# A change to a kernel

A Trainium2 kernel in raw Bass. Each change is traced through the code before it is run; then its result is given, and at the end why.

## The inputs

From the reference program:

~~~python
D_MODEL = 1024
BATCH = 1
SEQ = 256
DEPTH = 1
GRID_W = 64
CTX_LEN = 256
N_BRANCH = 3
D_BR = D_MODEL // 2
HY_ORDER = 2
HY_BANDS = 16
HY_POS_DIM = 1 + 2 * HY_BANDS
HY_FILTER_HID = 64
HY_DECAY_SLOW = 3.07
HY_DECAY_FAST = 15.35
FN_GROUPS = 4
FN_GROUP_W = D_BR // FN_GROUPS
ML_HEADS = 4
ML_HD = D_BR // ML_HEADS
ML_CHUNK = 128
ML_FGATE_LO = 3.0
ML_FGATE_HI = 6.0
P_HY = 3 * D_BR
P_FN = D_BR
P_ML = 4 * D_BR
P_MLG = 4 * ML_HEADS
P_GATE = N_BRANCH * D_MODEL
OFF_FN = P_HY
OFF_ML = OFF_FN + P_FN
OFF_MLG = OFF_ML + P_ML
OFF_GATE = OFF_MLG + P_MLG
P_TOT = OFF_GATE + P_GATE
MOE_GROUPS = 4
MOE_PER_GROUP = 4
MOE_EXPERTS = MOE_GROUPS * MOE_PER_GROUP
MOE_TOPK = 2
EXPERT_HID = D_MODEL // 4
EPS = 1e-6
DEPTH_2 = 4
HEAD_DIM = 64
ROT_DIM = HEAD_DIM // 4
ROPE_THETA = 500000.0
N_MIXERS = 3
A_HEADS = D_MODEL // HEAD_DIM
A_KV_HEADS = 4
A_WINDOW = 128
WIN_BLK = 128
B_HEADS = D_MODEL // HEAD_DIM
B_GROUPS = ((128, 1), (512, 4), (2048, 16))
MOBA_BLOCK = 256
NEG = -1e30
def setup_inputs(seed=0):
    out = dict(first_inputs(seed))
    for name, value in second_inputs(seed + 1).items():
        if name != "x":
            out[name + "_2"] = value
    return out
def setup_inputs(seed=0):
    import zlib
    import numpy as np
    out = dict(_drawn_inputs(seed))
    spreads = {}
    factors = {'ctx': 2.785,
     'norm1_w': 4.104,
     'norm2_w': 7.248,
     'hy_conv_b': 2.965,
     'hy_f_b1': 2.986,
     'hy_f_freq': 4.635,
     'ml_conv_b': 64.0,
     'ml_norm_w': 84.175,
     'moe_rg_b': 64.0,
     'moe_re_b': 49.858,
     'a_b_qkv_2': 7.484,
     'a_sinks_2': 8.0,
     'a_b_o_2': 3.163}
    for name, (base, spread) in spreads.items():
        noise = np.random.default_rng([zlib.crc32(name.encode()), seed]).standard_normal(out[name].shape)
        drawn = base * np.exp(spread * noise) if base else spread * noise
        out[name] = __import__('jax').numpy.asarray(drawn.astype(out[name].dtype))
    for name, factor in factors.items():
        out[name] = (out[name] * factor).astype(out[name].dtype)
    return out
~~~

## The kernel

This version passes the check below. Parts that the changes do not touch are left out, as marked.

~~~python
from contextlib import ExitStack
import numpy as np
import concourse.bass as bass
from concourse import mybir
F32 = mybir.dt.float32
F32R = mybir.dt.float32r
I32 = mybir.dt.int32
ACT = mybir.ActivationFunctionType
ALU = mybir.AluOpType
AX = mybir.AxisListType.X
P = 128
D = 1024
KT = D // P
T = 256
TT = T // P
DB = 512
BT = DB // P
MLH = 4
EXPERTS = 16
HD = 64
HEADS = 16
FF = 2816
NFF = FF // T
LAYERS = 4
KINDS = (0, 1, 2, 0)
GROUPS = {0: 1, 1: 3, 2: 1}
MASK_OF = {0: (0,), 1: (1, 2, 3), 2: (4,)}
ALPHA = (2 * LAYERS) ** 0.25
NEG = -1e30
UNIT = KT * P
CHUNK = 4
NCHUNK = 3
NRAW = CHUNK * NCHUNK
NSPLIT = 3
EPS_RMS = 1e-6
EPS_LN = 1e-5
TWO_PI = 2 * np.pi
VECS = [("c", 16), ("ada_b", 48), ("norm1_w", 8), ("norm2_w", 8), ("norm_f_w", 8), ("b_in", 52),
# ... lines 39 to 44 left out
NVEC = _n
ROWS = [("b_v", DB), ("b_gates", 16), ("b_route", 20), ("a_bv", 2 * T)]
# ... lines 47 to 50 left out
NROW = _n
CONSTS = [("ident", P), ("flip", P), ("rot", P), ("fn_c", 2 * P), ("freq", 1), ("tcol", 2), ("drop0", 2)]
# ... lines 53 to 56 left out
NCONST = _n
# ... lines 58 to 61 left out
    def ffn(what, n):
        for i in range(n + 1):
            if i < n:
                for part in ("gate0", "up0", "gate1", "up1"):
                    yield what, i, part
            if i:
                for part in ("down0", "down1"):
                    yield what, i - 1, part
    units += list(ffn("expert", EXPERTS))
    for layer, kind in enumerate(KINDS):
# ... lines 72 to 80 left out
def build_program(nc, a, out):
# ... lines 82 to 87 left out
    with ExitStack() as ctx:
        def sb(name, shape, dt=F32):
            return ctx.enter_context(nc.sbuf_tensor(name, shape, dt))
        def pb(name, shape):
            return ctx.enter_context(nc.psum_tensor(name, shape, F32))
        def alias(name, shape, base, offset, dt=F32R):
            return nc.alloc_sbuf_tensor_at(name, shape, dt, offset=base + 4 * offset)
# ... lines 95 to 110 left out
        ropes = sb("ropes", [P, 2, T])
# ... lines 112 to 125 left out
        ident = consts[:, COFF["ident"]:COFF["ident"] + P]
        flip = consts[:, COFF["flip"]:COFF["flip"] + P]
        rot = consts[:, COFF["rot"]:COFF["rot"] + P]
        fn_c = consts[:, COFF["fn_c"]:COFF["fn_c"] + 2 * P]
        def vec(name, i=0):
            return vecs[:, VOFF[name] + i:VOFF[name] + i + 1]
        def row(name, lo, n):
            return rows[0:1, ROFF[name] + lo:ROFF[name] + lo + n]
        pg = [pb(f"pg{i}", [P, 512]) for i in range(2)]
        pd = pb("pd", [P, 4, 512])
        pm = [pb(f"pm{i}", [P, 512]) for i in range(2)]
# ... lines 137 to 187 left out
        otl = alias("otl", [P, KT, T], rs_at, 0)
# ... lines 189 to 191 left out
        qr = ar[:, 4616:6152].rearrange("p (g m t) -> p g m t", g=3, m=2)
        kr = ar[:, 6152:7688].rearrange("p (g m t) -> p g m t", g=3, m=2)
        vt = ar[:, 7688:10760].rearrange("p (n g s c) -> p n g s c", n=2, g=3, s=2)
        pt = ar[:, 10760:11528].rearrange("p (n k) -> p n k", n=2)
        raw = ar[:, 11528:12552].rearrange("p (n m t) -> p n m t", n=2, m=2)
        rt = ar[:, 12552:13576].rearrange("p (n m t) -> p n m t", n=2, m=2)
        osb = ar[:, 13576:14088].rearrange("p (q h d) -> p q h d", q=2, h=4)
# ... lines 199 to 203 left out
        def S(name):
            if name not in sems:
                sems[name] = ctx.enter_context(nc.semaphore(name))
            return sems[name]
        for name in SEMAPHORES:
            S(name)
        landed = [ctx.enter_context(nc.semaphore(f"chunk{i}_landed")) for i in range(NCHUNK)]
        def await_chunk(eng, c):
            eng.wait_ge(landed[c % NCHUNK], 16 * (c // NCHUNK + 1))
        def chunk_units(c):
            lo = CHUNK * (c % NCHUNK)
            return ring[:, lo:lo + CHUNK, :].rearrange("p b (k c) -> p b k c", c=P)
# ... lines 216 to 259 left out
        def _(pe):
            held = [""]
            def mm(dst, lhs, rhs, start, stop, skip=False):
                ins = nc.tensor.matmul(dst, lhs, rhs, start=start, stop=stop, skip_group_check=skip)
                if held[0] == "two_used":
                    ins.then_inc(S("unit_used"), 2)
                    held[0] = ""
                elif held[0]:
                    ins.then_inc(S(held[0]), 1)
                    held[0] = ""
                return ins
            def use(c):
                await_chunk(pe, c)
                return chunk_units(c)
            def used(what="chunk_used"):
                assert not held[0]
                held[0] = what
            at = [split0]
            def unit(k_tiles=KT):
                n = at[0]
                at[0] += 1
                pe.wait_ge(S("low_done"), n - split0 + 1)
                w = wsplit[:, (n - split0) % NSPLIT, :, :]
                return [w[:, i, :].rearrange("p (k c) -> p k c", k=k_tiles) for i in range(2)]
            def three_pass(dst, lhs, rhs, nk=KT, k_wait=None, more=False):
                for k in range(nk):
                    if k_wait is not None:
                        pe.wait_ge(S("x_ready"), k_wait + k + 1)
                    for i, (l, r) in enumerate(((0, 0), (0, 1), (1, 0))):
                        last = mm(dst, lhs(l, k), rhs(r, k), k == 0 and i == 0,
                                  k == nk - 1 and i == 2 and not more)
                return last
            def product(dst, lhs, rhs, nk=KT):
                for k in range(nk):
                    last = mm(dst, lhs(k), rhs(k), k == 0, k == nk - 1)
                return last
# ... lines 296 to 314 left out
            def spread_sum(dst, src):
                for k in range(KT):
                    last = mm(dst, mean_w[:, :], src(k), k == 0, k == KT - 1)
                return last
            def norm_sums(n, layer_norm):
                if layer_norm:
                    for k in range(KT):
                        pe.wait_ge(S("res_ready"), 8 * (n - 1) + k + 1)
                        last = mm(pm[0][:, 0:T], mean_w[:, :], x[:, k, :], k == 0, k == KT - 1)
                    last.then_inc(S("ln_mean"), 1)
                for k in range(KT):
                    if k % 4 == 0:
                        pe.wait_ge(S("nrm_sq"), 2 * n + k // 4 + 1)
                    last = mm(pm[1][:, 0:T], mean_w[:, :], sq1[:, k, :], k == 0, k == KT - 1)
                last.then_inc(S("nrm_var"), 1)
# ... lines 330 to 333 left out
            def bank():
                j = job[0]
                if j >= 2:
                    pe.wait_ge(S("in_out"), j - 1)
                job[0] += 1
                return pg[j % 2]
# ... lines 340 to 382 left out
            mm(pm[1][0:4, 0:P], cb[:, 5, :], ident, True, True)
            mm(pm[1][0:4, P:T], cb[:, 4, :], ident, True, True).then_inc(S("back_rows"), 1)
            pe.wait_ge(S("rb_ready"), 1)
            pe.wait_ge(S("qk_silu"), 1)
# ... lines 387 to 505 left out
            def ffn_up(u, k_wait=None):
                for m in range(2):
                    if u:
                        pe.wait_ge(S("hid_raw"), 2 * (u - 1) + m + 1)
                    for b in range(2):
                        w = unit()
                        last = three_pass(pg[m][:, b * T:(b + 1) * T], lambda i, k: w[i][:, k, :],
                                          lambda i, k: xs[:, i, k, :], k_wait=k_wait if (m, b) == (0, 0) else None)
                        if b == 0:
                            used("unit_used")
                    last.then_inc(S("up_done"), 1)
                    used("unit_used")
            def ffn_down(u, opening, closing):
                pe.wait_ge(S("hid_ready"), 2 * u + 2)
                for k in range(2):
                    w = unit(1)
                    for m in range(KT):
                        for i, (l, r) in enumerate(((0, 0), (0, 1), (1, 0))):
                            last = mm(pd[:, m // 2, (m % 2) * T:(m % 2 + 1) * T], w[l][:, 0, m * P:(m + 1) * P],
                                      hid[:, u % 2, r, k, :], opening and k == 0 and i == 0 and m % 2 == 0,
                                      closing and k == 1 and i == 2, True)
                        if closing and k == 1 and m % 2:
                            last.then_inc(S("down_done"), 1)
                    used("unit_used")
            for e in range(EXPERTS):
                ffn_up(e)
                if e == 0:
                    pe.wait_ge(S("combine"), 1)
                    for s in range(TT):
                        last = mm(pm[1][0:16, s * P:(s + 1) * P], combine[:, 16 * s:16 * s + 16], ident, True, True)
                    last.then_inc(S("combine_t"), 1)
                    pe.wait_ge(S("cmt_ready"), 1)
                    for i in range(EXPERTS):
                        if i >= 8 and i % 2 == 0:
                            pe.wait_ge(S("comb_out"), i // 2 - 3)
                        last = mm(pd[:, (i // 2) % 4, (i % 2) * T:(i % 2 + 1) * T],
                                  ident[0:16, i:i + 1].to_broadcast([16, P]), cmt[:, :], True, True)
                        if i % 2:
                            last.then_inc(S("comb_done"), 1)
# ... lines 545 to 549 left out
            def values(dst, bias=None):
                n = at[0] - split0
                at[0] += 2
                assert n % NSPLIT + 2 <= NSPLIT
                pe.wait_ge(S("low_done"), n + 2)
                w = wsplit[:, n % NSPLIT:n % NSPLIT + 2, :, :]
                for t in range(TT):
                    cols = dst[:, t * T:(t + 1) * T]
                    for k in range(KT):
                        for i, (l, r) in enumerate(((0, 0), (1, 0), (0, 1))):
                            last = mm(cols, xs[:, l, k, t * P:(t + 1) * P], w[:, :, r, k * P:(k + 1) * P],
                                      k == 0 and i == 0, k == KT - 1 and i == 2 and bias is None)
                    if bias is not None:
                        last = mm(cols, ones[0:1, :], row("a_bv", bias, T), False, True)
                last.then_inc(S("v_done"), 1)
                used("two_used")
            def attn_project(q):
                layer, quad = q // 4, q % 4
                kind = KINDS[layer]
                first_wait = 8 * (1 + 2 * layer) if quad == 0 else None
                def job(e, i, tiles, first_wait=None):
                    if e >= 2:
                        pe.wait_ge(S("raw_out"), e - 1)
                    for m in range(tiles):
                        w = unit()
                        last = three_pass(pg[i][:, m * T:(m + 1) * T], lambda i, k: w[i][:, k, :],
                                          lambda i, k: xs[:, i, k, :], k_wait=first_wait)
                        first_wait = None
                        if m < tiles - 1:
                            used("unit_used")
                    last.then_inc(S("proj_done"), 1)
                    used("unit_used")
                if q >= 2:
                    pe.wait_ge(S("o_out"), q - 1 if q % 4 else q)
                for g in range(GROUPS[kind]):
                    e = 2 * (PROJ[q] + g)
                    if kind == 0:
                        job(e, 1, 1, first_wait)
                        if quad == 0:
                            if q:
                                pe.wait_ge(S("v_out"), VJOBS[q])
                            values(pm[1], (layer // 3) * T)
                    else:
                        if first_wait is not None:
                            for k in range(KT):
                                pe.wait_ge(S("x_ready"), first_wait + k + 1)
                            first_wait = None
                        pe.wait_ge(S("v_out"), VJOBS[q] + g)
                        values(pm[1])
                        job(e, 1, 2)
                    job(e + 1, 0, 2)
                    for i in range(2):
                        pe.wait_ge(S("raw_out"), e + i + 1)
                        if e + i:
                            pe.wait_ge(S("rope_done"), e + i)
                        for m in range(1 if kind == 0 and i == 0 else 2):
                            for half in range(2):
                                c = m * T + half * P
                                last = mm(pm[0][:, c:c + P], rot, raw[:, i, m, half * P:(half + 1) * P], True, True)
                        last.then_inc(S("rot_done"), 1)
            def attn_scores(q):
                kind = KINDS[q // 4]
                pe.wait_ge(S("rope_done"), 2 * PROJ[q + 1])
                for h in range(4):
                    for g in range(GROUPS[kind]):
                        u = 4 * PROJ[q] + h * GROUPS[kind] + g
                        if u >= 2:
                            pe.wait_ge(S("masked"), u - 1)
                        if q and u - 4 * PROJ[q] < 2:
                            pe.wait_ge(S("otl_out"), q)
                        lo = HD * (h % 2)
                        kh = 0 if kind == 0 else h // 2
                        mm(pd[:, u % 2, 0:P], qr[lo:lo + HD, g, h // 2, 0:P], kr[lo:lo + HD, g, kh, 0:P], True, True)
                        mm(pd[:, u % 2, P:P + T], qr[lo:lo + HD, g, h // 2, P:T], kr[lo:lo + HD, g, kh, :],
                           True, True).then_inc(S("scored"), 1)
            def attn_values(q):
                kind = KINDS[q // 4]
                G = GROUPS[kind]
                def weigh(j):
                    h, g = j // G, j % G
                    u = 4 * PROJ[q] + j
                    pe.wait_ge(S("pt_out"), u + 1)
                    col = 0 if kind == 0 else h * HD
                    v = vt[:, 0, 0, :, (q % 4) * HD:(q % 4 + 1) * HD] if kind == 0 else vt[:, q % 2, g, :, col:col + HD]
                    mm(pg[0][:, h * HD:(h + 1) * HD], pt[:, u % 2, 0:P], v[:, 0, :], g == 0, g == G - 1)
                    mm(pg[1][:, h * HD:(h + 1) * HD], pt[:, u % 2, P:2 * P], v[:, 0, :], g == 0, False)
                    return mm(pg[1][:, h * HD:(h + 1) * HD], pt[:, u % 2, 2 * P:3 * P], v[:, 1, :], False, g == G - 1)
                pe.wait_ge(S("raw_out"), 2 * PROJ[q + 1 if q % 4 == 3 else q + 2])
                for j in range(4 * G):
                    h, g = j // G, j % G
                    u = 4 * PROJ[q] + j
                    pe.wait_ge(S("exped"), 4 * q + h + 1)
                    if u >= 2:
                        pe.wait_ge(S("pt_out"), u - 1)
                    nc.tensor.transpose(pd[:, 2 + u % 2, 0:P], s0[:, h, g * P:(g + 1) * P], ident)
                    nc.tensor.transpose(pd[:, 2 + u % 2, P:2 * P], s1[:, h, g * T:g * T + P], ident)
                    nc.tensor.transpose(pd[:, 2 + u % 2, 2 * P:3 * P], s1[:, h, g * T + P:(g + 1) * T], ident
                                        ).then_inc(S("pt_done"), 1)
                    if j:
                        weigh(j - 1)
                weigh(4 * G - 1).then_inc(S("o_done"), 1)
                pe.wait_ge(S("o_out"), q + 1)
                for i in range(4):
                    last = nc.tensor.transpose(
                        pd[:, 0, (i // 2) * T + (i % 2) * P:(i // 2) * T + (i % 2 + 1) * P],
                        osb[:, i % 2, 2 * (i // 2):2 * (i // 2) + 2, :].rearrange("p h d -> p (h d)"), ident)
                last.then_inc(S("ot_done"), 1)
            for layer, kind in enumerate(KINDS):
                q0 = 4 * layer
                attn_project(q0)
                for q in range(q0, q0 + 4):
                    attn_scores(q)
                    if q < q0 + 3:
                        attn_project(q + 1)
                    attn_values(q)
                pe.wait_ge(S("otl_out"), q0 + 4)
                for j in range(4):
                    if j >= 2:
                        pe.wait_ge(S("res_ready"), 8 * (2 + 2 * layer) + 2 * (j - 1))
                    for i in range(2):
                        w = unit()
                        last = three_pass(pg[j % 2][:, i * T:(i + 1) * T], lambda i, k: w[i][:, k, :],
                                          lambda i, k: (oth, otl)[i][:, k, :])
                        if i == 0:
                            used("unit_used")
# ... lines 675 to 685 left out
        def _(act):
            steps = [0]
            def then(ins):
                steps[0] += 1
                ins.then_inc(S("scalar_step"), 1)
                act.wait_ge(S("scalar_step"), steps[0])
# ... lines 692 to 701 left out
            at = [split0]
            def split_to(n):
                while at[0] <= min(n, len(units) - 1):
                    s = at[0]
                    c = s // CHUNK
                    await_chunk(act, c)
                    if s >= split0 + NSPLIT:
                        act.wait_ge(S("unit_used"), s - split0 - NSPLIT + 1)
                    nc.scalar.copy(wsplit[:, (s - split0) % NSPLIT, 0, :], ring[:, s % NRAW, :]
                                   ).then_inc(S("high_done"), 1)
                    at[0] += 1
            act.wait_ge(S("loaded"), 16 * NLOADS)
            act.wait_ge(S("angles"), 1)
            nc.scalar.activation(ropes[:, :, :], ropes[:, :, :], ACT.Sin).then_inc(S("rope_sin"), 1)
            act.wait_ge(S("hy_arg"), 1)
            nc.scalar.activation(hyh[:, 3, :], hyh[:, 2, :], ACT.Sin).then_inc(S("hy_sin"), 1)
# ... lines 718 to 725 left out
            def log_root(n, width):
                act.wait_ge(S("nrm_eps"), n + 1)
                then(nc.scalar.activation(nrm[:, 1, 0:width], nrm[:, 0, 0:width], ACT.Ln))
                nc.scalar.activation(nrm[:, 1, 0:width], nrm[:, 1, 0:width], ACT.Exp, scale=-0.5
                                     ).then_inc(S("nrm_log"), 1)
            log_root(0, 2 * T)
            for half in range(2):
                act.wait_ge(S("nrm_scaled"), half + 1)
                for k in range(KT):
                    h = hc[:, k, half * T:(half + 1) * T]
                    nc.scalar.activation(h, h, ACT.Identity, bias=modv[:, k, half:half + 1],
                                         scale=gain[:, k, half:half + 1]).then_inc(S("h_ready"), 1)
            act.wait_ge(S("pads_zero"), 1)
            for j in range(32):
# ... lines 740 to 851 left out
            def squares(n, src, dst, wait):
                for half in range(2):
                    act.wait_ge(*wait(half))
                    nc.scalar.activation(dst[:, 4 * half:4 * half + 4, :], src[:, 4 * half:4 * half + 4, :],
                                         ACT.Square).then_inc(S("nrm_sq"), 1)
                log_root(n, T)
            def split_source(n, src):
                for k in range(KT):
                    act.wait_ge(S("x_full"), 8 * (n - 1) + k + 1)
                    nc.scalar.copy(xs[:, 0, k, :], src[:, k, :]).then_inc(S("x_high"), 1)
            squares(1, x, sq1, lambda half: (S("res_ready"), 4 * half + 4))
            split_to(split0 + NSPLIT - 1)
            split_source(1, h1)
            act.wait_ge(S("group_diff"), 1)
            nc.scalar.activation(route[:, 40:48], route[:, 40:48], ACT.Exp).then_inc(S("group_exp"), 1)
            act.wait_ge(S("pair_diff"), 1)
            nc.scalar.activation(route[:, 100:102], route[:, 100:102], ACT.Exp).then_inc(S("pair_exp"), 1)
            split_to(split0 + 3)
            act.wait_ge(S("combine_t"), 1)
            nc.scalar.copy(cmt[:, :], pm[1][0:16, 0:T]).then_inc(S("cmt_ready"), 1)
# ... lines 872 to 875 left out
            def ffn_act(u, s0, first, final):
                e = s0 + (0 if first else 6 * (u - UFIRST[u]) - 2)
                for m in range(2):
                    split_to(e + 2 * m + 3)
                    act.wait_ge(S("up_done"), 2 * u + m + 1)
                    if u:
                        act.wait_ge(S("hid_raw"), 2 * (u - 1) + m + 1)
                    nc.scalar.activation(silu_g[:, m, :], pg[m][:, 0:T], ACT.Silu).then_inc(S("silu_done"), 1)
                    act.wait_ge(S("hid_raw"), 2 * u + m + 1)
                    nc.scalar.copy(hid[:, u % 2, 0, m, :], htmp[:, m, :]).then_inc(S("hid_high"), 1)
                if final:
                    split_to(s0 + 6 * (u - UFIRST[u] + 1) + 1)
            for e in range(EXPERTS):
                ffn_act(e, split0, e == 0, e == EXPERTS - 1)
            squares(2, x, sq1, lambda half: (S("res_ready"), 8 + 4 * half + 4))
            split_source(2, x)
            def attn_gather(q):
                layer, kind = q // 4, KINDS[q // 4]
                end = QUNIT[q] - 1
                def take_values(g):
                    act.wait_ge(S("v_done"), VJOBS[q] + g + 1)
                    nc.scalar.copy(vt[:, 0 if kind == 0 else q % 2, g, :, :],
                                   pm[1][:, :].rearrange("p (s c) -> p s c", c=T)).then_inc(S("v_out"), 1)
                for g in range(GROUPS[kind]):
                    if kind:
                        end += 2
                        split_to(end + 1)
                        take_values(g)
                    for i in range(2):
                        e = 2 * (PROJ[q] + g) + i
                        end += 1 if kind == 0 and i == 0 else 2
                        split_to(end + 1)
                        act.wait_ge(S("proj_done"), e + 1)
                        if e >= 2:
                            act.wait_ge(S("rope_done"), e - 1)
                        if kind == 0:
                            if i:
                                for m in range(2):
                                    last = nc.scalar.activation(raw[:, 1, m, :], pg[0][:, m * T:(m + 1) * T], ACT.Identity,
                                                                bias=vec("a_bq", 8 * (layer // 3) + 2 * (q % 4) + m))
                            else:
                                last = nc.scalar.activation(raw[:, 0, 0, :], pg[1][:, 0:T], ACT.Identity,
                                                            bias=vec("a_bk", 4 * (layer // 3) + q % 4))
                        else:
                            last = nc.scalar.copy(raw[:, i, :, :], pg[1 - i][:, :].rearrange("p (m t) -> p m t", t=T))
                        last.then_inc(S("raw_out"), 1)
                        if kind == 0 and i == 0 and q % 4 == 0:
                            end += 2
                            split_to(end + 1)
                            take_values(0)
                split_to(end + 3)
            def attn_exp(q):
                kind = KINDS[q // 4]
                sink = 1 if kind == 0 else 0
                w = GROUPS[kind] * P
                for h in range(4):
                    act.wait_ge(S("smax"), 4 * q + h + 1)
                    nc.scalar.activation(s0[:, h, 0:w + sink], s0[:, h, 0:w + sink], ACT.Exp,
                                         bias=smx[:, 0, 0, h:h + 1], accum_out=smx[:, 1, 0, h:h + 1])
                    nc.scalar.activation(s1[:, h, 0:2 * w + sink], s1[:, h, 0:2 * w + sink], ACT.Exp,
                                         bias=smx[:, 0, 1, h:h + 1], accum_out=smx[:, 1, 1, h:h + 1]
                                         ).then_inc(S("exped"), 1)
            def attn_turn(q):
                G = GROUPS[KINDS[q // 4]]
                for j in range(4 * G):
                    u = 4 * PROJ[q] + j
                    act.wait_ge(S("pt_done"), u + 1)
                    nc.scalar.copy(pt[:, u % 2, :], pd[:, 2 + u % 2, 0:3 * P]).then_inc(S("pt_out"), 1)
                act.wait_ge(S("ot_done"), q + 1)
                nc.scalar.copy(oth[:, 2 * (q % 4):2 * (q % 4) + 2, :],
                               pd[:, 0, :].rearrange("p (k t) -> p k t", t=T)).then_inc(S("oth_out"), 1)
            for layer in range(LAYERS):
                q0 = 4 * layer
                attn_gather(q0)
                for q in range(q0, q0 + 4):
                    attn_exp(q)
                    if q < q0 + 3:
                        attn_gather(q + 1)
                    attn_turn(q)
                if KINDS[layer] == 0:
                    for k in range(KT):
                        last = nc.scalar.activation(x[:, k, :], x[:, k, :], ACT.Identity, scale=ALPHA,
                                                    bias=vec("a_bo", 8 * (layer // 3) + k))
                    last.then_inc(S("x_biased"), 1)
                last = first[("wo", layer)] + 7
                split_to(last + 2)
                for i in range(2):
                    n = 3 + 2 * layer + i
                    squares(n, x, sq1, lambda half: (S("ln_centered"), 2 * (n - 3) + half + 1))
                    if n < 2 + 2 * LAYERS:
                        split_source(n, x)
# ... lines 967 to 970 left out
        def _(dve):
            V = nc.vector
            steps = [0]
            def then(ins):
                steps[0] += 1
                ins.then_inc(S("vector_step"), 1)
                dve.wait_ge(S("vector_step"), steps[0])
            def wrap(arg, turns):
                then(V.tensor_scalar(turns, arg, 1.0 / TWO_PI, MAGIC, ALU.mult, ALU.add))
                then(V.tensor_scalar(turns, turns, MAGIC, None, ALU.subtract))
                for part in TWO_PI_PARTS:
                    then(V.scalar_tensor_tensor(arg, turns, -part, arg, ALU.mult, ALU.add))
                then(V.tensor_scalar(arg, arg, -PI32, PI32, ALU.max, ALU.min))
            def newton(y, v, t):
                then(V.tensor_tensor(t, y, y, ALU.mult))
                then(V.tensor_tensor(t, t, v, ALU.mult))
                then(V.tensor_scalar(t, t, -0.5, 1.5, ALU.mult, ALU.add))
                then(V.tensor_tensor(y, y, t, ALU.mult))
            at = [split0]
            def split_to(n):
                while at[0] <= min(n, len(units) - 1):
                    s = at[0]
                    dve.wait_ge(S("high_done"), s - split0 + 1)
                    w = wsplit[:, (s - split0) % NSPLIT, :, :]
                    V.tensor_tensor(w[:, 1, :], ring[:, s % NRAW, :], w[:, 0, :].bitcast(F32), ALU.subtract
                                    ).then_inc(S("low_done"), 1)
                    at[0] += 1
            dve.wait_ge(S("loaded"), 16 * NLOADS)
            then(V.tensor_copy(ropes[:, 0, :], posi[:, :]))
            then(V.tensor_scalar(ropes[:, 0, :], ropes[:, 0, :], consts[:, COFF["freq"]:COFF["freq"] + 1], None, ALU.mult))
            wrap(ropes[:, 0, :], ropes[:, 1, :])
            then(V.tensor_copy(ropes[:, 1, :], ropes[:, 0, :]))
            V.tensor_scalar(ropes[:, 0, :], ropes[:, 0, :], 0.5, None, ALU.mult).then_inc(S("angles"), 1)
            for i in range(2):
                dve.wait_ge(S("hy_net"), i + 1)
# ... lines 1006 to 1021 left out
            def root(n, width, eps):
                dve.wait_ge(S("nrm_var"), n + 1)
                V.tensor_scalar(nrm[:, 0, 0:width], pm[1][:, 0:width], eps, None, ALU.add).then_inc(S("nrm_eps"), 1)
                dve.wait_ge(S("nrm_log"), n + 1)
                newton(nrm[:, 1, 0:width], nrm[:, 0, 0:width], nrm[:, 2, 0:width])
            def scale_by_root(dst, src, lo=0, tiles=KT):
                return V.tensor_tensor(dst, src, nrm[:, 1, lo:lo + T].unsqueeze(1).to_broadcast([P, tiles, T]),
                                       ALU.mult)
# ... lines 1030 to 1038 left out
                def conv_taps(c):
                    if c < 8:
                        ch = c + 4 if c < 4 else c - 4
                        return [vec("ml_conv_w", 9 * ch + i) for i in range(9)], vec("ml_conv_b", ch)
                    return [vec("hy_conv_w", 9 * (c - 8) + i) for i in range(9)], vec("hy_conv_b", c - 8)
# ... lines 1044 to 1176 left out
            def residual(m, src, scalar=None, biased=False):
                if biased:
                    ins = V.tensor_tensor(x[:, m, :], x[:, m, :], src, ALU.add)
                elif scalar is None:
                    ins = V.scalar_tensor_tensor(x[:, m, :], x[:, m, :], ALPHA, src, ALU.mult, ALU.add)
                else:
                    ins = V.scalar_tensor_tensor(x[:, m, :], src, scalar, x[:, m, :], ALU.mult, ALU.add)
                ins.then_inc(S("res_ready"), 1)
            def square_residual(jobs0, mod=None, biased=False):
                for m in range(KT):
                    dve.wait_ge(S("square_done"), jobs0 + m // 2 + 1)
                    residual(m, pg[(m // 2) % 2][:, (m % 2) * T:(m % 2 + 1) * T],
                             None if mod is None else modv[:, mod + m, 0:1], biased)
            def down_residual(done0, mod=None):
                for m in range(KT):
                    dve.wait_ge(S("down_done"), done0 + m // 2 + 1)
                    residual(m, pd[:, m // 2, (m % 2) * T:(m % 2 + 1) * T],
                             None if mod is None else modv[:, mod + m, 0:1])
            def scaled(n, dst, gains, biases=None, final=False):
                def low(k):
                    dve.wait_ge(S("x_high"), 8 * (n - 1) + k + 1)
                    V.tensor_tensor(xs[:, 1, k, :], dst[:, k, :], xs[:, 0, k, :].bitcast(F32), ALU.subtract
                                    ).then_inc(S("x_ready"), 1)
                for half in range(2):
                    sl = slice(4 * half, 4 * half + 4)
                    scale_by_root(dst[:, sl, :], x[:, sl, :], tiles=4).then_inc(S("nrm_scaled"), 1)
                    dve.wait_ge(S("nrm_scaled"), 2 * n + half + 1)
                    for k in range(4 * half, 4 * half + 4):
                        b = (None, ALU.bypass) if biases is None else (biases(k), ALU.add)
                        V.tensor_scalar(dst[:, k, :], dst[:, k, :], gains(k), b[0], ALU.mult, b[1]
                                        ).then_inc(S("x_full"), 1)
                        if k and not final:
                            low(k - 1)
                if not final:
                    low(KT - 1)
# ... lines 1212 to 1216 left out
            R = route
# ... lines 1218 to 1226 left out
            def wide(v):
                return v.unsqueeze(2).to_broadcast([P, 2, 4])
            def first_hot(dst, values, top):
                then(V.tensor_tensor(dst, values, wide(top), ALU.is_equal))
                then(V.tensor_copy(seen, dst[:, :, 0:1]))
                for j in range(1, 4):
                    then(V.tensor_scalar(free, seen, -1.0, 1.0, ALU.mult, ALU.add))
                    then(V.tensor_tensor(seen, seen, dst[:, :, j:j + 1], ALU.max))
                    then(V.tensor_tensor(dst[:, :, j:j + 1], dst[:, :, j:j + 1], free, ALU.mult))
# ... lines 1236 to 1240 left out
            for g in range(4):
                dst = ein if g == 0 else etmp
                then(V.tensor_tensor(dst, lg[:, :, 4 + 4 * g:8 + 4 * g], oh3[:, :, g:g + 1].to_broadcast([P, 2, 4]),
                                     ALU.mult))
                if g:
# ... lines 1246 to 1263 left out
            for g in range(4):
                last = V.tensor_tensor(cmb[:, :, g, :], o1, oh3[:, :, g:g + 1].to_broadcast([P, 2, 4]), ALU.mult)
            last.then_inc(S("combine"), 1)
            def ffn_hidden(u, s0, first, final, expert=None):
                e = s0 + (0 if first else 6 * (u - UFIRST[u]) - 2)
                for m in range(2):
                    split_to(e + 2 * m + 3)
                    up = pg[m][:, T:2 * T]
                    dve.wait_ge(S("silu_done"), 2 * u + m + 1)
# ... lines 1273 to 1281 left out
                if final:
                    split_to(s0 + 6 * (u - UFIRST[u] + 1) + 1)
            split_to(split0 + 3)
            dve.wait_ge(S("comb_out"), 8)
            for e in range(EXPERTS):
                ffn_hidden(e, split0, e == 0, e == EXPERTS - 1, e)
            down_residual(0, 40)
            dve.wait_ge(S("res_ready"), 16)
            root(2, T, EPS_RMS)
            scaled(2, x, lambda k: vec("norm_f_w", k))
            def attn_rotate(q):
                kind = KINDS[q // 4]
                end = QUNIT[q] - 1
                for g in range(GROUPS[kind]):
                    if kind or q % 4 == 0:
                        end += 5 if kind == 0 else 6
                    else:
                        end += 3
                    split_to(end + 1)
                    for i in range(2):
                        e = 2 * (PROJ[q] + g) + i
                        nm = 1 if kind == 0 and i == 0 else 2
                        dve.wait_ge(S("rot_done"), e + 1)
                        cos, sin = (ropes[:, j, :].unsqueeze(1).to_broadcast([P, nm, T]) for j in range(2))
                        if e:
                            dve.wait_ge(S("rope_done"), e)
                        V.tensor_tensor(rt[:, 0, 0:nm, :], raw[:, i, 0:nm, :], cos, ALU.mult)
                        then(V.tensor_tensor(rt[:, 1, 0:nm, :],
                                             pm[0][:, 0:nm * T].rearrange("p (m t) -> p m t", t=T), sin, ALU.mult))
                        dst = (kr, qr)[i][:, g, 0:nm, :]
                        V.tensor_tensor(dst, rt[:, 0, 0:nm, :], rt[:, 1, 0:nm, :], ALU.add).then_inc(S("rope_done"), 1)
                split_to(end + 3)
            def attn_mask(q):
                layer, kind = q // 4, KINDS[q // 4]
                G = GROUPS[kind]
                for h in range(4):
                    for g in range(G):
                        u = 4 * PROJ[q] + h * G + g
                        dve.wait_ge(S("scored"), u + 1)
                        mask = masks[:, MASK_OF[kind][g], :]
                        V.scalar_tensor_tensor(s0[:, h, g * P:(g + 1) * P], pd[:, u % 2, 0:P], HD ** -0.5,
                                               mask[:, 0:P], ALU.mult, ALU.add)
                        last = V.scalar_tensor_tensor(s1[:, h, g * T:(g + 1) * T], pd[:, u % 2, P:P + T], HD ** -0.5,
                                                      mask[:, P:P + T], ALU.mult, ALU.add)
                        last.then_inc(S("masked"), 1)
                    if kind == 0:
                        sink = sinks[:, 16 * (layer // 3) + 4 * (q % 4) + h:16 * (layer // 3) + 4 * (q % 4) + h + 1]
                        V.tensor_copy(s0[:, h, P:P + 1], sink)
                        then(V.tensor_copy(s1[:, h, T:T + 1], sink))
                    else:
                        dve.wait_ge(S("masked"), 4 * PROJ[q] + (h + 1) * G)
                    ext = 1 if kind == 0 else 0
                    V.tensor_reduce(smx[:, 0, 0, h:h + 1], s0[:, h, 0:G * P + ext], AX, ALU.max, negate=True)
                    V.tensor_reduce(smx[:, 0, 1, h:h + 1], s1[:, h, 0:G * T + ext], AX, ALU.max, negate=True
                                    ).then_inc(S("smax"), 1)
            def attn_finish(q):
                dve.wait_ge(S("exped"), 4 * q + 4)
                then(V.reciprocal(smx[:, 2, :, :], smx[:, 1, :, :]))
                dve.wait_ge(S("o_done"), q + 1)
                for t in range(2):
                    last = V.tensor_tensor(osb[:, t, :, :], pg[t][:, 0:4 * HD].rearrange("p (h d) -> p h d", d=HD),
                                           smx[:, 2, t, :].unsqueeze(2).to_broadcast([P, 4, HD]), ALU.mult)
                last.then_inc(S("o_out"), 1)
                dve.wait_ge(S("oth_out"), q + 1)
                k = 2 * (q % 4)
                V.tensor_tensor(otl[:, k:k + 2, :], pd[:, 0, :].rearrange("p (k t) -> p k t", t=T),
                                oth[:, k:k + 2, :].bitcast(F32), ALU.subtract).then_inc(S("otl_out"), 1)
            def layer_norm(n):
                l = n - 3
                dve.wait_ge(S("ln_mean"), l + 1)
                for half in range(2):
                    sl = slice(4 * half, 4 * half + 4)
                    V.tensor_tensor(x[:, sl, :], x[:, sl, :],
                                    pm[0][:, 0:T].unsqueeze(1).to_broadcast([P, 4, T]), ALU.subtract
                                    ).then_inc(S("ln_centered"), 1)
                root(n, T, EPS_LN)
                o = 8 * (n - 3)
                scaled(n, x, lambda k: vec("ln_g", o + k), lambda k: vec("ln_b", o + k), n == 2 + 2 * LAYERS)
            dve.wait_ge(S("masks_landed"), 16)
            for layer in range(LAYERS):
                q0 = 4 * layer
                attn_rotate(q0)
                for q in range(q0, q0 + 4):
                    attn_mask(q)
                    if q < q0 + 3:
                        attn_rotate(q + 1)
                    attn_finish(q)
# ... lines 1369 to 1372 left out
                for m in range(KT):
                    split_to(last - 7 + 2 * (m // 2) + 1 + 2)
                    dve.wait_ge(S("square_done"), 4 * (1 + layer) + m // 2 + 1)
                    residual(m, pg[(m // 2) % 2][:, (m % 2) * T:(m % 2 + 1) * T], None, biased)
# ... lines 1377 to 1381 left out
PROJ = [0]
for _layer in range(LAYERS):
    for _quad in range(4):
        PROJ.append(PROJ[-1] + GROUPS[KINDS[_layer]])
VJOBS, QUNIT = [0], []
for _layer in range(LAYERS):
    for _quad in range(4):
        VJOBS.append(VJOBS[-1] + (GROUPS[KINDS[_layer]] if KINDS[_layer] else int(_quad == 0)))
        _key = [i for i, u in enumerate(plan()) if u[0:3] == ("qkv", _layer, _quad)]
        QUNIT.append(_key[0])
UFIRST = [0] * EXPERTS + [EXPERTS + NFF * layer for layer in range(LAYERS) for _ in range(NFF)]
NLOADS = 13
MAGIC = 12582912.0
PI32 = 3.1415925
TWO_PI_PARTS = (6.28125, 0.0019350051879882812, float(np.float32(TWO_PI - 6.28125 - 0.0019350051879882812)))
SEMAPHORES = ["loaded", "constants"]
def constants():
    c = np.zeros((P, NCONST), np.float32)
    p = np.arange(P)
    def put(name, v):
        v = np.asarray(v, np.float32).reshape(P, -1)
        c[:, COFF[name]:COFF[name] + v.shape[1]] = v
    put("ident", np.eye(P))
    put("flip", np.eye(P)[::-1])
    rot = np.zeros((P, P))
    for head in (0, HD):
        for d in range(8):
            rot[head + d + 8, head + d] = -1.0
            rot[head + d, head + d + 8] = 1.0
    put("rot", rot)
    ch = 2 * np.pi * np.outer(p, p) / P
# ... lines 1413 to 1421 left out
    cos, nsin = np.cos(ang), -np.sin(ang)
# ... lines 1423 to 1450 left out
    def fm(u):
        return np.ascontiguousarray(u).reshape(-1, P).T
    def blocks(w):
        k, n = w.shape
        return w.reshape(k // P, P, n // P, P).transpose(1, 2, 0, 3).reshape(P, -1)
    def ktiles(w):
        return w.reshape(w.shape[0] // P, P, -1).transpose(1, 0, 2).reshape(P, -1)
    w_in, b_in = v["w_in"][0], v["b_in"][0]
    q0 = 4 * DB
# ... lines 1460 to 1483 left out
    def columns(w, lo, n=P):
        return ktiles(w[:, lo:lo + n])
    win = np.concatenate([np.arange(q0 + 2 * DB, q0 + 3 * DB), cols])
    branch = np.stack([blocks(v["w_branch"][0, b]).reshape(P, KT, -1) for b in range(3)], 2).reshape(P, -1)
    def swiglu(gate, up, down, part):
        i = int(part[-1])
        if part.startswith("down"):
            return down[i * P:(i + 1) * P]
        return columns(gate if part.startswith("gate") else up, i * P)
# ... lines 1493 to 1527 left out
def kernel(**inputs):
    import concourse.bacc as bacc
    from concourse.bass_utils import run_bass_kernel_spmd
    v = {k: np.asarray(u) for k, u in inputs.items()}
    arrays = {f"in_{k}": u for k, u in {**lay_out(v), **constants()}.items()}
    nc = bacc.Bacc("TRN2", target_bir_lowering=False, num_devices=1)
    aps = {k[3:]: nc.dram_tensor(k, u.shape, mybir.dt.from_np(u.dtype), kind="ExternalInput").ap()
           for k, u in arrays.items()}
    out = nc.dram_tensor("out_xt", (D, T), F32, kind="ExternalOutput").ap()
    build_program(nc, aps, out)
    r = run_bass_kernel_spmd(nc, [arrays], core_ids=[0])
    return np.ascontiguousarray(r.results[0]["out_xt"].T)[None]
~~~

## The check

Each version is built for the chip and then run in the instruction-level simulator with its race detector on. The run must end, and the outputs must be finite and agree with the reference within bounds. A version can fail by a data race, a semaphore race, a deadlock, NaN or inf, wrong values, a read of memory that it has not written, or a refusal by the build. The simulator fills memory that was never written with NaN and refuses most reads of bytes that still belong to an earlier tile.

## Change 1, to the kernel above

~~~diff
--- before.py
+++ after.py
@@ -596,17 +596,28 @@
                             first_wait = None
                         pe.wait_ge(S("v_out"), VJOBS[q] + g)
                         values(pm[1])
+                        if g:
+                            attn_turned_pairs(kind, e - 1)
                         job(e, 1, 2)
                     job(e + 1, 0, 2)
-                    for i in range(2):
-                        pe.wait_ge(S("raw_out"), e + i + 1)
-                        if e + i:
-                            pe.wait_ge(S("rope_done"), e + i)
-                        for m in range(1 if kind == 0 and i == 0 else 2):
-                            for half in range(2):
-                                c = m * T + half * P
-                                last = mm(pm[0][:, c:c + P], rot, raw[:, i, m, half * P:(half + 1) * P], True, True)
-                        last.then_inc(S("rot_done"), 1)
+                    attn_turned_pairs(kind, e)
+            def attn_turned_pairs(kind, e):
+                i = e % 2
+                pe.wait_ge(S("raw_out"), e + 1)
+                if e:
+                    pe.wait_ge(S("rope_done"), e)
+                for m in range(1 if kind == 0 and i == 0 else 2):
+                    for half in range(2):
+                        c = m * T + half * P
+                        last = mm(pm[0][:, c:c + P], rot, raw[:, i, m, half * P:(half + 1) * P], True, True)
+                last.then_inc(S("rot_done"), 1)
+            def attn_outputs(q):
+                pe.wait_ge(S("o_out"), q + 1)
+                for i in range(4):
+                    last = nc.tensor.transpose(
+                        pd[:, 2, (i // 2) * T + (i % 2) * P:(i // 2) * T + (i % 2 + 1) * P],
+                        osb[:, i % 2, 2 * (i // 2):2 * (i // 2) + 2, :].rearrange("p h d -> p (h d)"), ident)
+                last.then_inc(S("ot_done"), 1)
             def attn_scores(q):
                 kind = KINDS[q // 4]
                 pe.wait_ge(S("rope_done"), 2 * PROJ[q + 1])
@@ -615,8 +626,8 @@
                         u = 4 * PROJ[q] + h * GROUPS[kind] + g
                         if u >= 2:
                             pe.wait_ge(S("masked"), u - 1)
-                        if q and u - 4 * PROJ[q] < 2:
-                            pe.wait_ge(S("otl_out"), q)
+                        if q % 4 and u - 4 * PROJ[q] == 2:
+                            attn_outputs(q - 1)
                         lo = HD * (h % 2)
                         kh = 0 if kind == 0 else h // 2
                         mm(pd[:, u % 2, 0:P], qr[lo:lo + HD, g, h // 2, 0:P], kr[lo:lo + HD, g, kh, 0:P], True, True)
@@ -635,6 +646,8 @@
                     mm(pg[1][:, h * HD:(h + 1) * HD], pt[:, u % 2, P:2 * P], v[:, 0, :], g == 0, False)
                     return mm(pg[1][:, h * HD:(h + 1) * HD], pt[:, u % 2, 2 * P:3 * P], v[:, 1, :], False, g == G - 1)
                 pe.wait_ge(S("raw_out"), 2 * PROJ[q + 1 if q % 4 == 3 else q + 2])
+                if q:
+                    pe.wait_ge(S("otl_out"), q)
                 for j in range(4 * G):
                     h, g = j // G, j % G
                     u = 4 * PROJ[q] + j
@@ -647,16 +660,15 @@
                                         ).then_inc(S("pt_done"), 1)
                     if j:
                         weigh(j - 1)
+                    if j == 1 and q % 4 < 3:
+                        attn_turned_pairs(kind, 2 * PROJ[q + 2] - 1)
                 weigh(4 * G - 1).then_inc(S("o_done"), 1)
-                pe.wait_ge(S("o_out"), q + 1)
-                for i in range(4):
-                    last = nc.tensor.transpose(
-                        pd[:, 0, (i // 2) * T + (i % 2) * P:(i // 2) * T + (i % 2 + 1) * P],
-                        osb[:, i % 2, 2 * (i // 2):2 * (i // 2) + 2, :].rearrange("p h d -> p (h d)"), ident)
-                last.then_inc(S("ot_done"), 1)
+                if q % 4 == 3:
+                    attn_outputs(q)
             for layer, kind in enumerate(KINDS):
                 q0 = 4 * layer
                 attn_project(q0)
+                attn_turned_pairs(kind, 2 * PROJ[q0 + 1] - 1)
                 for q in range(q0, q0 + 4):
                     attn_scores(q)
                     if q < q0 + 3:
@@ -899,12 +911,12 @@
                 for g in range(GROUPS[kind]):
                     if kind:
                         end += 2
-                        split_to(end + 1)
+                        split_to(end + 2)
                         take_values(g)
                     for i in range(2):
                         e = 2 * (PROJ[q] + g) + i
                         end += 1 if kind == 0 and i == 0 else 2
-                        split_to(end + 1)
+                        split_to(end + (1 if kind == 0 and i == 0 and q % 4 == 0 else 2))
                         act.wait_ge(S("proj_done"), e + 1)
                         if e >= 2:
                             act.wait_ge(S("rope_done"), e - 1)
@@ -943,7 +955,7 @@
                     nc.scalar.copy(pt[:, u % 2, :], pd[:, 2 + u % 2, 0:3 * P]).then_inc(S("pt_out"), 1)
                 act.wait_ge(S("ot_done"), q + 1)
                 nc.scalar.copy(oth[:, 2 * (q % 4):2 * (q % 4) + 2, :],
-                               pd[:, 0, :].rearrange("p (k t) -> p k t", t=T)).then_inc(S("oth_out"), 1)
+                               pd[:, 2, :].rearrange("p (k t) -> p k t", t=T)).then_inc(S("oth_out"), 1)
             for layer in range(LAYERS):
                 q0 = 4 * layer
                 attn_gather(q0)
@@ -1291,26 +1303,30 @@
             scaled(2, x, lambda k: vec("norm_f_w", k))
             def attn_rotate(q):
                 kind = KINDS[q // 4]
-                end = QUNIT[q] - 1
+                start = QUNIT[q]
+                def rope(e):
+                    i = e % 2
+                    nm = 1 if kind == 0 and i == 0 else 2
+                    dve.wait_ge(S("rot_done"), e + 1)
+                    cos, sin = (ropes[:, j, :].unsqueeze(1).to_broadcast([P, nm, T]) for j in range(2))
+                    if e:
+                        dve.wait_ge(S("rope_done"), e)
+                    V.tensor_tensor(rt[:, 0, 0:nm, :], raw[:, i, 0:nm, :], cos, ALU.mult)
+                    then(V.tensor_tensor(rt[:, 1, 0:nm, :],
+                                         pm[0][:, 0:nm * T].rearrange("p (m t) -> p m t", t=T), sin, ALU.mult))
+                    dst = (kr, qr)[i][:, e // 2 - PROJ[q], 0:nm, :]
+                    V.tensor_tensor(dst, rt[:, 0, 0:nm, :], rt[:, 1, 0:nm, :], ALU.add).then_inc(S("rope_done"), 1)
                 for g in range(GROUPS[kind]):
-                    if kind or q % 4 == 0:
-                        end += 5 if kind == 0 else 6
-                    else:
-                        end += 3
-                    split_to(end + 1)
-                    for i in range(2):
-                        e = 2 * (PROJ[q] + g) + i
-                        nm = 1 if kind == 0 and i == 0 else 2
-                        dve.wait_ge(S("rot_done"), e + 1)
-                        cos, sin = (ropes[:, j, :].unsqueeze(1).to_broadcast([P, nm, T]) for j in range(2))
-                        if e:
-                            dve.wait_ge(S("rope_done"), e)
-                        V.tensor_tensor(rt[:, 0, 0:nm, :], raw[:, i, 0:nm, :], cos, ALU.mult)
-                        then(V.tensor_tensor(rt[:, 1, 0:nm, :],
-                                             pm[0][:, 0:nm * T].rearrange("p (m t) -> p m t", t=T), sin, ALU.mult))
-                        dst = (kr, qr)[i][:, g, 0:nm, :]
-                        V.tensor_tensor(dst, rt[:, 0, 0:nm, :], rt[:, 1, 0:nm, :], ALU.add).then_inc(S("rope_done"), 1)
-                split_to(end + 3)
+                    e = 2 * (PROJ[q] + g)
+                    if g:
+                        split_to(start + 3)
+                        rope(e - 1)
+                    end = start + (5 if kind else 4 if q % 4 == 0 else 2)
+                    split_to(end + 2)
+                    rope(e)
+                    split_to(end + 3)
+                    start = end + 1
+                rope(2 * PROJ[q + 1] - 1)
             def attn_mask(q):
                 layer, kind = q // 4, KINDS[q // 4]
                 G = GROUPS[kind]
@@ -1344,7 +1360,7 @@
                 last.then_inc(S("o_out"), 1)
                 dve.wait_ge(S("oth_out"), q + 1)
                 k = 2 * (q % 4)
-                V.tensor_tensor(otl[:, k:k + 2, :], pd[:, 0, :].rearrange("p (k t) -> p k t", t=T),
+                V.tensor_tensor(otl[:, k:k + 2, :], pd[:, 2, :].rearrange("p (k t) -> p k t", t=T),
                                 oth[:, k:k + 2, :].bitcast(F32), ALU.subtract).then_inc(S("otl_out"), 1)
             def layer_norm(n):
                 l = n - 3
~~~

### Trace

1. The hunks, in order.
 - PE `attn_project`: the rotation of both jobs moves out into `attn_turned_pairs(kind, e)`. It uses `raw`, `pm[0]`, `raw_out`, `rope_done`, `rot_done`.
 - PE, new `attn_outputs(q)`: transposes of `osb` go to `pd` bank 2 instead of 0 (`o_out`, `ot_done`).
 - PE `attn_scores`: the `otl_out` wait is removed; `attn_outputs(q - 1)` is called at local unit 2.
 - PE `attn_values`: gains an `otl_out` wait, calls `attn_turned_pairs` at j == 1, and calls `attn_outputs` only for the last quad.
 - PE layer loop: one `attn_turned_pairs` after the first projection.
 - ACT `attn_gather`: `split_to` depths change (`wsplit`, `high_done`, `unit_used`).
 - ACT `attn_turn`: reads `pd` bank 2.
 - DVE `attn_rotate`: new `rope(e)`, new split order, last rope at the end.
 - DVE `attn_finish`: reads `pd` bank 2.

2. Names and operands. `attn_turned_pairs` and `attn_outputs` are defined after `attn_project`, but the first call comes from the layer loop below both definitions, so the closures resolve. `pd[:, 2, ...]` is PSUM written by PE and read by ACT and DVE, which the PSUM page allows. `osb` is written by DVE before `o_out`. No new memory is taken.

3. Does each rotation still run once and in order? PROJ runs 0,1,2,3,4,7,10,13,16,17,... For q=0: e=0 in `attn_project`, then `2 * PROJ[1] - 1` = 1 in the layer loop. For q=1: e=2 in `attn_project(1)`, then in `attn_values(0)` at j=1, `2 * PROJ[2] - 1` = 3. For layer 1, q=4 (G=3): e=8, then 9 (`e - 1` with e=10), 10, 11, 12, then 13 in the layer loop. `rot_done` reaches e+1 in order, matching DVE `rope(e)`. `pe.wait_ge(S("rope_done"), e)` protects `pm[0]` from being overwritten. The order holds.

4. Do the split depths stall the first quad? Let s be `QUNIT[0]`; units are k: s, v: s+1 and s+2, q: s+3 and s+4. ACT goes to s+1 before job 0, to s+3 before the values, then to s+6. Splitting s+6 waits for unit s+3 to be used; PE uses it in job 1, which has e=1 and no `raw_out` wait. DVE does `split_to(s + 6)`, then `rope(0)`, then s+7, which needs unit s+4 used, also by job 1; ACT reaches s+7 by its final `split_to(end + 3)`. `rope(1)` follows PE's layer-loop call. No stall here.

5. Next quad, q=1, units s+5, s+6, s+7. ACT is at s+7 already, then s+9 needs s+6 used: job 3 waits `raw_out` >= 2, already met. `raw_out` for e=3 needs `rope_done` >= 2, met. DVE: `split_to(s + 9)`, `rope(2)` (PE e=2 after job 3), s+10, then `rope(3)`. `rope(3)` needs PE inside `attn_values(0)`: `raw_out` >= 4 met by `attn_gather(1)`, `exped` from `attn_exp(0)`, and at j=1 `weigh(0)` waits `pt_out` >= 1 from `attn_turn(0)`, which ACT reaches after the gather. PE then issues e=3 and DVE proceeds to `attn_finish(0)`. This closes.

6. Do the early score units overwrite anything? At q=0 the scores use `pd` banks 0 and 1, and the probability transposes use banks 2 and 3 behind `pt_out`. The outputs now go to bank 2 after the quad's transposes; `o_out` follows `o_done`, which follows the last `weigh` and therefore `pt_out` for the last unit. The move to bank 2 thus lets scores of the next quad fill banks 0 and 1 first; the next quad's write of bank 2 is behind the new `pe.wait_ge(S("otl_out"), q)`. No overlap.

7. Can PE reach the moved `attn_outputs(0)`? In `attn_scores(1)` the order is: `if u >= 2: pe.wait_ge(S("masked"), u - 1)`, and only then `if q % 4 and u - 4 * PROJ[q] == 2: attn_outputs(q - 1)`. With q=1, `4 * PROJ[1]` = 4, so u runs 4, 5, 6, 7.
 - u=4 waits `masked` >= 3; met by quad 0, which supplies 4.
 - u=5 waits `masked` >= 4; met.
 - u=6 waits `masked` >= 5, then would call `attn_outputs(0)`.
 The fifth `masked` increment comes from DVE `attn_mask(1)`, its first unit.

8. Can DVE give that fifth increment? Its loop is `attn_mask(q)`, `attn_rotate(q + 1)`, `attn_finish(q)`, so `attn_finish(0)` precedes `attn_mask(1)` on the queue. `attn_finish(0)` increments `o_out` and then runs `dve.wait_ge(S("oth_out"), q + 1)`, that is, `oth_out` >= 1. The diff changes only the bank in this function and leaves that wait in place.

9. Who gives `oth_out`? ACT in `attn_turn(0)`, after `act.wait_ge(S("ot_done"), q + 1)`, that is, `ot_done` >= 1. `ot_done` is incremented only by `attn_outputs`, whose first call stands behind PE's `masked` >= 5. The old code issued these transposes at the end of `attn_values(0)`, needing just `o_out`, before any score of quad 1. The cycle is: PE on `masked` 5, DVE on `oth_out` 1, ACT on `ot_done` 1, back to PE.

10. Could another stream break the cycle? Score units 4 and 5 are issued and complete, so `scored` reaches 6, but DVE does not get to read them. Every printed increment of `masked` is in `attn_mask`. PE has no other path to `attn_outputs(0)`: q=0 has `q % 4` of 0, so the `q % 4 == 3` branch does not take it. The VectorE and ScalarE queues are strict FIFO as the Trainium skill's PSUM page states, and their waits stand in program order, so nothing overtakes. The cycle does not depend on timing.

11. Remaining places, briefly. The other layers meet the same ordering at local unit 2, also with G=3 (q=5: u=30 waits `masked` >= 29 while 28 exist). The left-out lines of `plan` bear on the split counts, but not on this cycle.

12. Weighing. The rotations, bank 2 reuse and first-layer splits close on their waits. The placement of `attn_outputs(q - 1)` after a wait on the next quad's first mask, while that mask is queued behind the result of those very transposes, stops all three engines on every schedule in layer 0, quad 1. No race or bad read was found ahead of that point. The forecast is a deadlock.

Verdict before the run: it deadlocks (chance of passing: 3 in 100).

### Result

The version deadlocked.

~~~text
DeadlockException: Deadlock detected!
simulate(): machine quiescent with 29 timeline(s) still parked — deadlock:
  core 0 I-174: parked on SemWait { wait: SyncWait { sync_type: semaphore, id: 106, ant_name: Some("low_done"), wait_mode: sem_ge_imm, wait_value: Some(108), wait_reg: None }, receive_overhead_ns: 0 }
  core 0 I-17630: parked on SemWait { wait: SyncWait { sync_type: semaphore, id: 191, ant_name: Some("ot_done"), wait_mode: sem_ge_imm, wait_value: Some(1), wait_reg: None }, receive_overhead_ns: 8 }
  core 0 I-21633: parked on SemWait { wait: SyncWait { sync_type: semaphore, id: 223, ant_name: Some("oth_out"), wait_mode: sem_ge_imm, wait_value: Some(1), wait_reg: None }, receive_overhead_ns: 7 }
[cut]
~~~

## Trying a fix

Steps 7 to 9 found it: ScalarE parks on `ot_done` 1, VectorE on `oth_out` 1; TensorE's `masked` 5 falls in the cut. `low_done` 108 is likely the weight loader's wait, starved by VectorE. `attn_outputs(q - 1)` must precede the `masked` wait.

~~~diff
--- before.py
+++ after.py
@@ -625,8 +625,8 @@
                     for g in range(GROUPS[kind]):
                         u = 4 * PROJ[q] + h * GROUPS[kind] + g
+                        if q % 4 and u - 4 * PROJ[q] == 2:
+                            attn_outputs(q - 1)
                         if u >= 2:
                             pe.wait_ge(S("masked"), u - 1)
-                        if q % 4 and u - 4 * PROJ[q] == 2:
-                            attn_outputs(q - 1)
                         lo = HD * (h % 2)
                         kh = 0 if kind == 0 else h // 2
~~~

After two score units TensorE waits only for `o_out` q, which the finished `attn_values(q - 1)` permits. `ot_done`, `oth_out`, `otl_out` and the next mask then follow, also with three groups. Bank 2 was drained before `o_done`, and its next writes wait on `otl_out`. The risk is a second fault hidden behind the first: the split depths in layers 1 and 2 recount cleanly, but the loader and the output-projection splits rest on left-out lines. Chance of passing: 88 in 100.

The patched version passed the check.

The simulator run ended, race-free and with values in bounds; the patched version was not run on a chip. The swap cures the cycle and adds no wait: the transposes still come after two score units, as in the change. One run tested it with the rest of the change, so the split depths are not proven singly. The try's reading of `low_done` 108 as the loader's wait was a guess at left-out lines.

## Why change 1 failed

The deciding rule is that each engine runs its waits in program order, so waits that form a cycle across three queues never end. Before the change the transposes stood at the end of `attn_values(q)`, behind `o_out` alone and ahead of every score unit of the next quad. A chip would hang too, though not run there: the Trainium skill's page on debugging hangs lists unsatisfiable semaphore waits as a cause.

The trace in hindsight. The forecast was right, and steps 7 to 9 decided it. The message prints the DVE and ACT waits with the values of those steps; PE's wait is not visible in the uncut lines. Recounting gives the same 4 mask increments, `scored` at 6, and for q=5 the wait for 29 against 28. The last split of step 5, s+10, gives 107 splits if s is split0 + 96, one below the count in the message. The patched version's run bears out, for the simulator, the rotation order of step 3, the split depths of steps 4 and 5 and the bank 2 reuse of step 6. Step 11 left `plan` open, and its absence did not matter.

To carry over. When a producer's work is postponed into a later iteration, list the waits now standing in front of it on its queue, and check that none needs an increment that stands, directly or through other engines, behind a wait for that work.
